# A change to a kernel

A Trainium2 kernel in raw Bass. Each change is traced through the code before it is run; then its result is given, and at the end why.

## The inputs

From the reference program:

~~~python
D_MODEL = 1024
BATCH = 1
SEQ = 512
DEPTH = 1
ROPE_THETA = 500000.0
NORM_EPS = 1e-6
BLOCK_Q = 128
MLA_HEADS = 8
MLA_NOPE_DIM = 64
MLA_ROPE_DIM = 32
MLA_QK_DIM = MLA_NOPE_DIM + MLA_ROPE_DIM
MLA_V_DIM = 64
MLA_Q_RANK = 384
MLA_KV_RANK = 256
MLA_WIDTH = MLA_HEADS * MLA_V_DIM
DIFF_HEADS = 4
DIFF_HEAD_DIM = 64
DIFF_V_DIM = 2 * DIFF_HEAD_DIM
DIFF_ROT_DIM = DIFF_HEAD_DIM // 4
DIFF_QK_WIDTH = DIFF_HEADS * 2 * DIFF_HEAD_DIM
DIFF_WIDTH = DIFF_HEADS * DIFF_V_DIM
N_BRANCHES = 2
IN_SIZES = (MLA_Q_RANK, MLA_KV_RANK, MLA_ROPE_DIM, DIFF_QK_WIDTH, DIFF_QK_WIDTH, DIFF_WIDTH, N_BRANCHES * D_MODEL)
IN_WIDTH = MLA_Q_RANK + MLA_KV_RANK + MLA_ROPE_DIM + 2 * DIFF_QK_WIDTH + DIFF_WIDTH + N_BRANCHES * D_MODEL
FFN_HIDDEN = ((-(-8 * D_MODEL // 3) + 255) // 256) * 256
CHUNK = 64
EPS = 1e-6
ATT_HEADS = 16
ATT_KV_HEADS = 2
HEAD_DIM = 64
ATT_GROUP = ATT_HEADS // ATT_KV_HEADS
ATT_WIDTH = ATT_HEADS * HEAD_DIM
KV_WIDTH = ATT_KV_HEADS * HEAD_DIM
def setup_inputs(seed=0):
    out = dict(first_inputs(seed))
    for name, value in second_inputs(seed + 1).items():
        if name != "x":
            out[name + "_2"] = value
    return out
def setup_inputs(seed=0):
    import zlib
    import numpy as np
    out = dict(_drawn_inputs(seed))
    spreads = {}
    factors = {'norm_mix_g': 3.063,
     'b_gate': 3.195,
     'mla_q_norm_g': 8.0,
     'mla_kv_norm_g': 8.0,
     'diff_lambda_k1': 8.0,
     'diff_lambda_q2': 8.0,
     'diff_subln_g': 6.647,
     'norm_ffn_g': 3.972,
     'norm_final_g': 2.842,
     'norm_g_2': 3.021,
     'b_merge_2': 24.562,
     'att_sinks_2': 64.0,
     'sg_b_2': 2.905,
     'sg_ln_g_2': 8.0,
     'sg_ln_b_2': 29.666}
    for name, (base, spread) in spreads.items():
        noise = np.random.default_rng([zlib.crc32(name.encode()), seed]).standard_normal(out[name].shape)
        drawn = base * np.exp(spread * noise) if base else spread * noise
        out[name] = __import__('jax').numpy.asarray(drawn.astype(out[name].dtype))
    for name, factor in factors.items():
        out[name] = (out[name] * factor).astype(out[name].dtype)
    return out
~~~

## The kernel

This version passes the check below. Parts that the changes do not touch are left out, as marked.

~~~python
import math
from contextlib import ExitStack
import concourse.bass as bass
from concourse import mybir
ALU = mybir.AluOpType
ACT = mybir.ActivationFunctionType
AX = mybir.AxisListType
F32 = mybir.dt.float32
F32R = mybir.dt.float32r
I32 = mybir.dt.int32
P = 128
S = 512
TT = S // P
D = 1024
KD = D // P
UNIT = 2048
EPS = 1e-6
NEG = -1e30
MH, MN, MR, MV = 8, 64, 32, 64
MQ = MN + MR
QR, KVR = 384, 256
LAT = QR + KVR + MR
DH, DD, DV = 4, 64, 128
FF = 2816
KF = FF // P
LAMBDA_INIT = 0.8 - 0.6 * math.exp(0.0)
AH, AG, AD = 16, 2, 64
CHUNK = 64
ROWS = [("norm_mix_g", 8), ("b_gate", 16), ("mla_q_norm_g", 3), ("mla_kv_norm_g", 2), ("diff_subln_g", 1),
# ... lines 30 to 33 left out
NROWS = sum(c for _, c in ROWS)
COUNTS = [("lat", 3), ("dv", 2), ("qn", 2), ("qp", 1), ("kn", 2), ("mv", 1), ("dk", 2), ("dq", 2),
# ... lines 36 to 43 left out
NU = _u
DOWN_K = (2, 4, 4, 4, 4, 4)
WIDE = {"lat": 2, "mv": 1, "dv": 2, "out": 2, "down": 6, "vs": 2, "wo": 2}
GROUP, PLACE, FULL = [], [], {}
_g = _first = 0
for _n, _c in COUNTS:
    for _i in range(_c):
        _per = 0 if (_n, _i) == ("lat", 2) else WIDE.get(_n, 0)
        _at = _i % _per if _per else 0
        GROUP.append(_g)
# ... lines 54 to 61 left out
def group_of(u):
    return GROUP[u]
def window_head(i, e):
    return 4 * (i // 2) + i % 2 + 2 * e
ACT_FREED = ([group_of(U0[n]) + i for n in ("dk", "dq") for i in range(2)]
# ... lines 67 to 69 left out
             + [group_of(U0[n]) + i for n in ("za", "ga", "gs") for i in range(4)])
LAG = 3
class Stream:
    def __init__(self, first, per, weights):
        self.first, self.per = first, per
        total, begins = sum(per), [sum(per[:i]) for i in range(len(per))]
        self.cuts = [total * sum(weights[:p]) // sum(weights) for p in range(len(weights) + 1)]
        def step_of(n):
            return next(p for p in range(len(weights)) if self.cuts[p + 1] > n)
        self.begins = begins
        self.banks = {}
        self.starts = {}
        for i, (n0, n) in enumerate(zip(begins, per)):
            self.starts.setdefault(step_of(n0), []).append(first + i)
            for m in range(2):
                self.banks.setdefault(step_of(n0 + (m + 1) * n // 2 - 1) + 1, []).append((first + i, m))
    def started(self, p):
        return self.starts.get(p, ())
    def pieces(self, p):
        a, b = self.cuts[p], self.cuts[p + 1]
        return [(self.first + i, max(a, n0) - n0, min(b, n0 + n) - n0)
                for i, (n0, n) in enumerate(zip(self.begins, self.per)) if a < b and n0 < b and a < n0 + n]
MLA_STEPS = 4 * MH + LAG
MLA_STREAM = Stream(U0["dk"], [48] * 4, [0, 0, 1] + [2] * (MLA_STEPS - 3))
DIFF_STEPS = 4 * DH + LAG + 4
DIFF_STREAM = Stream(U0["gate_m"] + 1, [24, 48, 24, 48, 24, 48, 24, 48],
                     [2] * 4 * DH + [4] * LAG + [5, 5, 5, 0])
WIN_PIECES = 32
WIN_STEPS = WIN_PIECES + LAG + 2
WIN_STREAM = Stream(U0["zs"], [48] * 4, [1] * WIN_STEPS)
def act_freed(g, m):
    return 2 * sum(a < g for a in ACT_FREED) + m + 1
def dve_freed(g, m):
    return 2 * (g - sum(a < g for a in ACT_FREED)) + m + 1
def scaled_when(t, n, by_dve, by_act):
    d, a = 3 * (n - 1), 2 * (n - 1)
    return (((by_dve, d + 1),), ((by_act, a + 1),), ((by_dve, d + 2),), ((by_dve, d + 3), (by_act, a + 2)))[t]
def freed(u, m):
    return dve_freed(group_of(u) + m // 2, m % 2)
def first_full(g):
    return FULL[g, 0][1]
def build(nc, A):
    with ExitStack() as ctx:
        def sem(name):
            return ctx.enter_context(nc.semaphore(name))
        def sems(names):
            return [sem(n) for n in names.split()]
        def keep(name, shape, dt=F32):
            return ctx.enter_context(nc.sbuf_tensor(name, shape, dt))
        def overlay(*tensors):
            with ExitStack() as sub:
                return [sub.enter_context(nc.sbuf_tensor(n, s, d)) for n, s, d in tensors]
# ... lines 122 to 140 left out
        (x_in, x_sc, rows, lamv, pos_i, pos_i2, pos_f, rt) = overlay(
            ("x_in", [P, TT, D], F32), ("x_sc", [P, TT, D], F32), ("rows", [P, P], F32), ("lamv", [P, 4, DD], F32),
            ("pos_i", [P, S], I32), ("pos_i2", [P, S], I32), ("pos_f", [P, 2, S], F32), ("rt", [P, 4, S], F32))
        (qm, km, vm, dk, dv, om_hi, om_lo, prob, qd) = overlay(
            ("qm", [P, MH, S], F32), ("km", [P, MH, S], F32), ("vm", [P, TT, MH * MV], F32), ("dk", [P, DH, S], F32),
            ("dv", [P, TT, S], F32), ("om_hi", [P, 4, S], F32R), ("om_lo", [P, 4, S], F32R), ("prob", [P, 4, S], F32),
            ("qd", [P, 2 * DH, S], F32R))
        (kd_hi, kd_lo, gates, _, od) = overlay(
            ("kd_hi", [P, 2 * DH, S], F32R), ("kd_lo", [P, 2 * DH, S], F32R), ("gates", [P, 8, S], F32),
            ("pad_od", [P, 16, S], F32), ("od", [P, DH, 2, S], F32R))
        (gates_b,) = overlay(("gates_b", [P, 8, S], F32))
# ... lines 152 to 157 left out
        with ExitStack() as b2:
            def b2keep(name, shape, dt=F32):
                return b2.enter_context(nc.sbuf_tensor(name, shape, dt))
            def b2share(*tensors):
                with ExitStack() as sub:
                    return [sub.enter_context(nc.sbuf_tensor(n, s, d)) for n, s, d in tensors]
# ... lines 164 to 177 left out
        ps_mm = ctx.enter_context(nc.psum_tensor("ps_mm", [P, 4, S], F32))
        ps_s = ctx.enter_context(nc.psum_tensor("ps_s", [P, 2, S], F32))
        ps_t = ctx.enter_context(nc.psum_tensor("ps_t", [P, S], F32))
        ps_o = ctx.enter_context(nc.psum_tensor("ps_o", [P, S], F32))
        def side_bank(k):
            return (ps_s[:, 0, :], ps_s[:, 1, :], ps_t[:, :], ps_o[:, :])[k % 4]
        at = [0]
        def cut(n):
            at[0] += n
            assert at[0] <= 384
            return small[:, at[0] - n:at[0]]
# ... lines 189 to 215 left out
        nope_kept, qp_roped, q_spread = sems("nope_kept qp_roped q_spread")
        d_swapped, d_roped, qd_hi_made, qd_lo_made, kd_hi_made, kd_lo_made = sems(
            "d_swapped d_roped qd_hi_made qd_lo_made kd_hi_made kd_lo_made")
        (s_full, max_made, exp_made, p_ready, t_full, pt_made, pv_done, o_hi_made, o_free) = sems(
            "s_full max_made exp_made p_ready t_full pt_made pv_done o_hi_made o_free")
        (diff_s_full, diff_max_made, diff_exp_made, diff_p_ready, diff_t_full, diff_pt_made, diff_pv_done,
         diff_rinv_made) = sems(
# ... lines 223 to 238 left out
        def chunks(ap):
            return ap.rearrange("a (k p) n -> p (a k) n", p=P)
# ... lines 241 to 246 left out
        C_DQ, C_DK, C_DV = LAT, LAT + 512, LAT + 1024
        C_G = LAT + 1536
        C2 = {"q2": 0, "kv2": 1024, "za": 1280, "u2": 2304, "vs": 3328, "zs": 4352, "ga": 5376, "gs": 6400}
        def unit_source(u):
# ... lines 251 to 254 left out
            def wide(m, c, at, ks=(4, 4)):
                k0 = sum(ks[:at])
                return m[:, k0:k0 + ks[at], c:c + 512], ks[at], 512
# ... lines 258 to 282 left out
            if name in ("dq", "dk"):
                b = {"dq": C_DQ, "dk": C_DK}[name]
                return w_in[:, :, b + c0:b + c0 + w], 8, w
            if name == "mrg_d":
# ... lines 287 to 291 left out
        def slot(t, s, k, w):
            return t[:, s, 0:k * w].rearrange("p (k n) -> p k n", k=k)
        block = ctx.enter_context(nc.Block())
        @block.sync
        def _(sp):
            def load(u, s, src, k, w):
                dst = slot(stage, s, k, w)
                if len(src.shape) == 4:
                    dst = dst.rearrange("p k (h e) -> p k h e", h=src.shape[2])
                    for kk in range(k):
                        sp.dma_start(dst[:, kk], src[:, kk]).then_inc(w_landed[s], 16)
                else:
                    sp.dma_start(dst, src).then_inc(w_landed[s], 16)
            def straight(u):
                if u >= 2:
                    sp.wait_ge(w_lo_made, u - 1)
                load(u, u % 2, *unit_source(u))
# ... lines 309 to 317 left out
            for i, name in enumerate(("diff_lambda_q1", "diff_lambda_k1", "diff_lambda_q2", "diff_lambda_k2")):
                sp.dma_start(lamv[:, i, :], A[name].broadcast_to([P, DD])).then_inc(lam_landed, 16)
            sp.dma_start(sinkb, A["att_sinks_2"].broadcast_to([P, AH])).then_inc(sink_landed, 16)
            for u in range(1, U0["out"]):
# ... lines 322 to 362 left out
        def landed_count(u):
            def dmas(v):
                return 3 if U0["qn"] <= v < U0["kn"] else 2 if U0["kn"] <= v < U0["dk"] else 1
            return 16 * sum(dmas(v) for v in range(u % 2, u + 1, 2))
        @block.gpsimd
        def _(pool):
# ... lines 369 to 384 left out
            G = nc.gpsimd
            linked = [4]
            def linked_after(ins):
                linked[0] += 1
                ins.then_inc(pool_chain, 1)
                pool.wait_ge(pool_chain, linked[0])
            for n in range(2 * DH):
                dst = dk[:, n, :] if n < DH else dq[:, n % 2, :]
                t = tmp[:, n % 2, :]
                pool.wait_ge(d_swapped, n + 1)
# ... lines 395 to 416 left out
        def _(act):
            def hi(u):
                s = u % 2
                src, k, w = unit_source(u)
                act.wait_ge(w_landed[s], landed_count(u))
                if u >= 2:
                    act.wait_ge(w_used, u - 1)
                nc.scalar.activation(w_hi[:, s, 0:k * w], stage[:, s, 0:k * w], ACT.Copy).then_inc(w_hi_made, 1)
            def bank(u, b):
                g, m = group_of(u) + b // 2, b % 2
                by, count = FULL[g, m]
                if by == "first":
                    act.wait_ge(first_bank_full, count)
                else:
                    act.wait_ge(w_used, count)
                return ps_mm[:, 2 * (g % 2) + m, :]
            def hi_half(u, h):
                s = u % 2
                src, k, w = unit_source(u)
                act.wait_ge(w_landed[s], landed_count(u))
                if u >= 2:
                    act.wait_ge(w_used, u - 1)
                n = k * w // 2
                ins = nc.scalar.activation(w_hi[:, s, h * n:(h + 1) * n], stage[:, s, h * n:(h + 1) * n], ACT.Copy)
                if h:
                    ins.then_inc(w_hi_made, 1)
            def squares(src, out, acc, signal):
                nc.scalar.activation(out, src, ACT.Square, accum_out=acc).then_inc(signal, 1)
            def norm_hi_chunk(row, base, k):
                act.wait_ge(norm_turned, base + k + 1)
                nc.scalar.activation(act_hi[:, k, :], side_bank(k), ACT.Copy,
                                     scale=col[:, ROW0[row] + k:ROW0[row] + k + 1]).then_inc(norm_hi, 1)
            def norm_hi_chunks(row, base):
                for k in range(KD):
                    norm_hi_chunk(row, base, k)
            def gate_bank(u, m, c):
                nc.scalar.activation((gates, gates_b)[c // 8][:, c % 8, :], bank(u, m), ACT.Tanh, scale=0.5,
                                     bias=hcol[:, ROW0["b_gate"] + c:ROW0["b_gate"] + c + 1]).then_inc(bank_free_act, 1)
            def diff_bank(u, m):
                n = 2 * (u - U0["dk"]) + m
                if n < DH:
                    nc.scalar.activation(dk[:, n, :], bank(u, m), ACT.Copy).then_inc(bank_free_act, 1)
                else:
                    if n >= DH + 2:
                        act.wait_ge(qd_lo_made, 2 * (n - DH - 1))
                    nc.scalar.activation(dq[:, n % 2, :], bank(u, m), ACT.Copy, scale=DD ** -0.5
                                         ).then_inc(bank_free_act, 1)
            def diff_q_hi(hd):
                act.wait_ge(d_roped, DH + hd + 1)
                for e in range(2):
                    rr = slice(e * DD, e * DD + DD)
                    nc.scalar.activation(qd[rr, 2 * hd + e, :], dq[rr, hd % 2, :], ACT.Copy).then_inc(qd_hi_made, 1)
            def diff_k_hi(hd):
                act.wait_ge(d_roped, hd + 1)
                act.wait_ge(s_full, 4 * MH)
                for e in range(2):
                    for half in range(2):
                        nc.scalar.activation(kd_hi[half * DD:half * DD + DD, 2 * hd + e, :], dk[e * DD:e * DD + DD, hd, :],
                                             ACT.Copy).then_inc(kd_hi_made, 1)
            def scale_tiles(out, src, c0=0, signal=norm_scaled_act):
                for t, n in ((1, D), (3, D // 2)):
                    nc.scalar.activation(out[:, t, 0:n], src[:, t, 0:n], ACT.Copy, scale=rstd[:, c0 + t:c0 + t + 1]
                                         ).then_inc(signal, 1)
            def half_scale(m, made, out, src, signal):
                act.wait_ge(rstd_made, made)
                t, n = ((1, D), (3, D // 2))[m]
                nc.scalar.activation(out[:, t, 0:n], src[:, t, 0:n], ACT.Copy, scale=rstd[:, t:t + 1]
                                     ).then_inc(signal, 1)
            def part_squares(i, t, kind, src, out, signal):
                c = 8 * kind + 4 * i + t
                squares(src[:, t, 512 * i:512 * i + 512], out, part[:, c:c + 1], signal)
            for t in range(TT):
                act.wait_ge(x_landed[t], 16)
                squares(x_in[:, t, :], x_sc[:, t, :], ssq[:, t:t + 1], norm_squared)
            act.wait_ge(rstd_made, 1)
            scale_tiles(x_sc, x_in)
            act.wait_ge(cols_made, 1)
            act.wait_ge(w_landed[0], landed_count(0))
            for k in range(KD):
                if k < 4:
                    cc = slice(512 * k, 512 * k + 512)
                    ins = nc.scalar.activation(w_hi[:, 0, cc], stage[:, 0, cc], ACT.Copy)
                if k == 3:
                    ins.then_inc(w_hi_made, 1)
# ... lines 501 to 517 left out
                act.wait_ge(lat_squared, 2 * t + 2)
            hi(5)
            for i in range(5):
                row = ROW0["mla_q_norm_g"] + i
                act.wait_ge(lat_turned, i + 1)
                nc.scalar.activation(lt_hi[:, i, :], side_bank(i), ACT.Copy, scale=col[:, row:row + 1]
                                     ).then_inc(lat_hi, 1)
            def spread_q(h):
                if h % 4 == 0:
                    act.wait_ge(qp_roped, h // 4 + 1)
                nc.scalar.activation(qm[MN:MQ, h, :], prob[32 * (h % 4):32 * (h % 4) + 32, 2 + h // 4, :],
                                     ACT.Copy).then_inc(q_spread, 1)
            for u in range(U0["qn"] + 1, U0["dk"] + 1):
                hi(u)
                v = u - 1
                if v < U0["qp"] or U0["kn"] <= v < U0["mv"]:
                    dst, i, scale = (qm, v - U0["qn"], MQ ** -0.5) if v < U0["qp"] else (km, v - U0["kn"], 1.0)
                    for m in range(2):
                        nc.scalar.activation(dst[0:MN, 4 * i + 2 * m + 1, :], bank(v, m)[MN:P, :],
                                             ACT.Copy, scale=scale).then_inc(nope_kept, 1)
                if v == U0["kn"] + 1 or v == U0["mv"]:
                    for h in range(2 * (v - U0["kn"]) - 2, 2 * (v - U0["kn"])):
                        spread_q(h)
            NP = 4 * MH
            for p in range(MLA_STEPS + DH):
                if p > LAG and (p - LAG - 1) % 4 == 3 and p - LAG - 1 < NP:
                    h = (p - LAG - 1) // 4
                    rr = slice((h % 2) * MV, (h % 2) * MV + MV)
                    act.wait_ge(pv_done, p - LAG)
                    nc.scalar.activation(om_hi[rr, h // 2, :], ps_o[rr, :], ACT.Copy).then_inc(o_hi_made, 1)
                if LAG <= p < NP + LAG:
                    q = p - LAG
                    n = P * (q % 4 + 1)
                    act.wait_ge(t_full, q + 1)
                    if q >= 2:
                        act.wait_ge(pv_done, q - 1)
                    nc.scalar.activation(pt[:, q % 2, 0:n], ps_t[:, 0:n], ACT.Copy).then_inc(pt_made, 1)
                if p < NP:
                    n = P * (p % 4 + 1)
                    act.wait_ge(max_made, p + 1)
                    if p in (2, 3):
                        act.wait_ge(q_spread, 4 * (p - 1))
                    if p >= 4:
                        act.wait_ge(t_full, p - 3)
                    nc.scalar.activation(prob[:, p % 4, 0:n], ps_s[:, p % 2, 0:n], ACT.Exp,
                                         bias=nmax[:, p % 4:p % 4 + 1],
                                         accum_out=rsum[:, p % 4:p % 4 + 1]).then_inc(exp_made, 1)
                if p < 2:
                    spread_q(4 + 2 * p)
                    spread_q(5 + 2 * p)
                for u, m in MLA_STREAM.banks.get(p, ()):
                    diff_bank(u, m)
                for u, m in MLA_STREAM.banks.get(p - 2, ()):
                    if u >= U0["dq"]:
                        diff_q_hi(2 * (u - U0["dq"]) + m)
                if NP + LAG <= p < NP + LAG + DH:
                    diff_k_hi(p - NP - LAG)
                for h in range(2):
                    for u in MLA_STREAM.started(p - 1 - h):
                        hi_half(u + 1, h)
                if p == MLA_STEPS + 1:
                    hi(U0["gate_m"] + 1)
            for m in range(2):
                gate_bank(U0["gate_m"], m, m)
            NP = 4 * DH
            for p in range(DIFF_STEPS + 1):
                hd, r = (p - LAG - 4) // 4, (p - LAG - 4) % 4
                if 0 <= hd < DH and r == 0:
                    act.wait_ge(diff_pv_done, 4 * hd + 4)
                    act.wait_ge(diff_rinv_made, hd + 1)
                    if hd:
                        act.wait_ge(o_turned, hd)
                    for t in range(TT):
                        c = 4 * (hd % 2) + t
                        nc.scalar.activation(o_sb[:, t * P:(t + 1) * P], ps_o[:, t * P:(t + 1) * P], ACT.Copy,
                                             scale=diff_rinv[:, c:c + 1]).then_inc(o_copied, 1)
                if 0 <= hd < DH and r == 3:
                    act.wait_ge(o_turned, hd + 1)
                    nc.scalar.activation(od[:, hd, 0, :], ps_t[:, :], ACT.Copy,
                                         scale=col[:, ROW0["diff_subln_g"]:ROW0["diff_subln_g"] + 1]
                                         ).then_inc(od_hi_made, 1)
                if LAG <= p < NP + LAG:
# ... lines 600 to 602 left out
                    if q >= 2:
                        act.wait_ge(diff_pv_done, q - 1)
                    nc.scalar.activation(pt[:, q % 2, 0:n], ps_t[:, 0:n], ACT.Copy).then_inc(diff_pt_made, 1)
                if p < NP:
                    n = P * (p % 4 + 1)
# ... lines 608 to 617 left out
                if 0 <= hd < DH and r == 0:
                    for t in range(TT):
                        act.wait_ge(o_copied, 4 * hd + t + 1)
                        squares(o_sb[:, t * P:(t + 1) * P], o_sq[:, t * P:(t + 1) * P], diff_ssq[:, t:t + 1], o_squared)
                for u, m in DIFF_STREAM.banks.get(p, ()):
                    i = u - U0["gate_m"]
                    if u >= U0["gate_b"]:
                        gate_bank(u, m, 8 + m)
                    elif i % 2 == 0:
                        if i == 4 and m == 0:
                            act.wait_ge(kd_lo_made, 4 * DH)
                        gate_bank(u, m, i + m)
                for u in DIFF_STREAM.started(p):
# ... lines 631 to 635 left out
            for c in range(-1, 8):
                if c % 2 and c < 7:
                    hi(U0["mrg_d"] + (c + 1) // 2 + 1)
                if c >= 0:
                    act.wait_ge(merged, c + 1)
                    nc.scalar.activation(act_hi[:, c, :], gates[:, c, :], ACT.Copy, scale=0.5).then_inc(merged_hi, 1)
            def hi_at(u, s, count, k, w):
                act.wait_ge(w_landed[s], count)
                act.wait_ge(w_used, u - 1)
                nc.scalar.activation(w_hi[:, s, 0:k * w], stage[:, s, 0:k * w], ACT.Copy).then_inc(w_hi_made, 1)
            uf = U0["ffn"]
            gf = group_of(uf)
# ... lines 648 to 661 left out
            with act.Fori(0, KF // 2) as j:
# ... lines 663 to 674 left out
                for m in range(2):
                    act.wait_ge(bank_free, j * 2 + freed(uf + 1, m))
                    nc.scalar.activation(h_hi[:, bass.ds(j * 2 + m, 1), :], sl[:, m:m + 1, :], ACT.Copy
                                         ).then_inc(h_hi_made, 1)
            ud = U0["down"]
# ... lines 680 to 695 left out
            for i in range(4):
                for m in range(2):
# ... lines 698 to 701 left out
                    for e in range(2):
                        rr = slice(e * AD, e * AD + AD)
                        nc.scalar.activation(q_split[rr, 2 * n + e, :], prob2[rr, m, :], ACT.Copy
                                             ).then_inc(q2_hi_made, 1)
            def z_bank(u, m):
                if u > U0["zs"]:
                    act.wait_ge(bank_free, freed(u - 1, m))
                nc.scalar.activation(tmp[:, m, :], bank(u, m), ACT.Tanh, scale=0.5
                                     ).then_inc(z_tanh, 1)
            act.wait_ge(k_roped, 1)
            for g in range(AG):
                for e in range(2):
                    nc.scalar.activation(k_hi[e * AD:e * AD + AD, g, :], kv[g * AD:g * AD + AD, 1, :], ACT.Copy
                                         ).then_inc(k_hi_made, 1)
            for i in range(4):
# ... lines 717 to 720 left out
            NP = WIN_PIECES
            for p in range(WIN_STEPS + 1):
                if LAG <= p < NP + LAG:
# ... lines 724 to 727 left out
                    if q // 8:
                        nc.scalar.activation(pt2[:, q % 2, :], ps_t[:, :], ACT.Copy).then_inc(win_pt_made, 1)
                    else:
                        nc.scalar.activation(pt2[:, q % 2, :].rearrange("p (e n) -> p e n", e=2)[:, :, P:2 * P],
                                             ps_t[:, :].rearrange("p (e n) -> p e n", e=2)[:, :, P:2 * P], ACT.Copy
                                             ).then_inc(win_pt_made, 1)
                if p < NP:
# ... lines 735 to 745 left out
                if p >= 1 and (p - 1) % 4 == 3 and p - 1 < NP:
                    act.wait_ge(sink_diff, (p - 1) // 4 + 1)
                    nc.scalar.activation(esink, dsink, ACT.Exp).then_inc(sink_exp, 1)
                for u, m in WIN_STREAM.banks.get(p, ()):
                    z_bank(u, m)
                for h in range(2):
                    for u in WIN_STREAM.started(p - 1 - h):
                        hi_half(u + 1, h)
            for i in range(4):
# ... lines 755 to 762 left out
                for c in (2 * i, 2 * i + 1):
                    nc.scalar.activation(at_hi[:, c, :], gz[:, c, :], ACT.Copy).then_inc(at_hi_made, 1)
            for i in range(4):
                u = U0["vs"] + i
# ... lines 767 to 777 left out
            def sig_bank(u, m, dst, c, row):
                nc.scalar.activation(dst[:, c, :], bank(u, m), ACT.Sigmoid,
                                     bias=col[:, row:row + 1]).then_inc(bank_free_act, 1)
# ... lines 781 to 789 left out
            for g in range(8):
# ... lines 791 to 793 left out
                act.wait_ge(mix_gated, g + 1)
                nc.scalar.activation(at_hi[:, g, :], tmp[:, g % 2, :], ACT.Copy).then_inc(sg_hi_made, 1)
                sig_bank(u, m, gu, g, ROW0["b_merge_2"] + 8 + g)
            for i in range(4):
                u = U0["sgo"] + i
                hi(u + 1)
                for m in range(2):
                    c = 2 * i + m
                    act.wait_ge(y_sum, c + 1)
                    nc.scalar.activation(act_hi[:, c, :], gu[:, c, :], ACT.Copy).then_inc(y_hi_made, 1)
            for i in range(4):
                u = U0["wo"] + i
# ... lines 806 to 815 left out
        def _(dve):
            V = nc.vector
            chain = [0]
            def link(ins):
                chain[0] += 1
                ins.then_inc(dve_chain, 1)
                return chain[0]
            def after(n):
                dve.wait_ge(dve_chain, n)
            def lo(u):
                s = u % 2
                src, k, w = unit_source(u)
                dve.wait_ge(w_hi_made, u + 1)
                V.tensor_tensor(w_lo[:, s, 0:k * w], stage[:, s, 0:k * w], w_hi[:, s, 0:k * w].bitcast(F32),
                                ALU.subtract).then_inc(w_lo_made, 1)
            def lo_half(u, h):
                s = u % 2
                src, k, w = unit_source(u)
                dve.wait_ge(w_hi_made, u + 1)
                n = k * w // 2
                ins = V.tensor_tensor(w_lo[:, s, h * n:(h + 1) * n], stage[:, s, h * n:(h + 1) * n],
                                      w_hi[:, s, h * n:(h + 1) * n].bitcast(F32), ALU.subtract)
                if h:
                    ins.then_inc(w_lo_made, 1)
            def bank(u, b):
                g, m = group_of(u) + b // 2, b % 2
                by, count = FULL[g, m]
                if by == "first":
                    dve.wait_ge(first_bank_full, count)
                else:
                    dve.wait_ge(w_used, count)
                return ps_mm[:, 2 * (g % 2) + m, :]
# ... lines 848 to 860 left out
            def rsqrt(n, scale, made=None, c0=0):
                after(link(V.tensor_scalar(var[:, c0:c0 + n], ssq[:, c0:c0 + n], scale, EPS, ALU.mult, ALU.add)))
                rsqrt_of(n, made, c0)
            def add_parts(kinds=1):
                after(link(V.tensor_reduce(ssq[:, 0:4 * kinds],
                                           part[:, 0:8 * kinds].rearrange("p (c i t) -> p c t i", c=kinds, i=2),
                                           AX.X, ALU.add)))
            def half_norm(m, signal, due, made, out, src, scaled):
                dve.wait_ge(signal, due)
                after(link(V.tensor_reduce(ssq[:, 2 * m:2 * m + 2],
                                           part[:, 0:8].rearrange("p (i t) -> p t i", i=2)[:, 2 * m:2 * m + 2, :],
                                           AX.X, ALU.add)))
                rsqrt(2, 1.0 / D, made, 2 * m)
                for t, n in (((0, 0),), ((2, 0), (3, D // 2)))[m]:
                    V.tensor_scalar(out[:, t, n:D], src[:, t, n:D], rstd[:, t:t + 1], None, ALU.mult
                                    ).then_inc(scaled, 1)
            def norm_lo_chunk(row, base, k):
                dve.wait_ge(norm_hi, base + k + 1)
                V.scalar_tensor_tensor(out=act_lo[:, k, :], in0=side_bank(k),
                                       scalar=col[:, ROW0[row] + k:ROW0[row] + k + 1],
                                       in1=act_hi[:, k, :].bitcast(F32), op0=ALU.mult, op1=ALU.subtract
                                       ).then_inc(norm_lo, 1)
            def norm_lo_chunks(row, base):
                for k in range(KD):
                    norm_lo_chunk(row, base, k)
            def token_rows(ap, w):
                return ap[:, 0:2 * w].rearrange("p (t n) -> p t n", t=2)
# ... lines 888 to 898 left out
            def scale_tiles(out, src, c0=0, signal=norm_scaled):
                for t, n in ((0, 0), (2, 0), (3, D // 2)):
                    V.tensor_scalar(out[:, t, n:D], src[:, t, n:D], rstd[:, c0 + t:c0 + t + 1], None, ALU.mult
                                    ).then_inc(signal, 1)
# ... lines 903 to 905 left out
            for k in range(KD):
                dve.wait_ge(norm_hi, k + 1)
                if k < 4:
                    cc = slice(512 * k, 512 * k + 512)
                    ins = V.tensor_tensor(w_lo[:, 0, cc], stage[:, 0, cc], w_hi[:, 0, cc].bitcast(F32), ALU.subtract)
                if k == 3:
                    ins.then_inc(w_lo_made, 1)
# ... lines 913 to 918 left out
            def angles(n, table_row, pos):
# ... lines 920 to 929 left out
                after(link(V.tensor_scalar(kk, ang, 1.0 / two_pi, magic, ALU.mult, ALU.add)))
                after(link(V.tensor_scalar(kk, kk, magic, None, ALU.subtract)))
                prev = ang
                for c in (c1, c2, c3, c4):
                    after(link(V.scalar_tensor_tensor(out=r, in0=kk, scalar=-c, in1=prev, op0=ALU.mult, op1=ALU.add)))
                    prev = r
                after(link(V.tensor_scalar(r, r, 3.1415925, -3.1415925, ALU.min, ALU.max)))
                V.scalar_tensor_tensor(out=ar, in0=r, scalar=-1.0, in1=r, op0=ALU.mult, op1=ALU.max
                                       ).then_inc(angle_ready, 1)
            dve.wait_ge(pos_landed, 16)
# ... lines 940 to 942 left out
            def keep_latents(u):
                if u == 1:
                    for t in range(TT):
                        V.tensor_copy(lat[:, t, 0:512], bank(u, t)).then_inc(bank_free, 1)
                else:
                    for m in range(2):
                        V.tensor_copy(lat[:, 2 * m:2 * m + 2, 512:LAT], token_rows(bank(u, m), LAT - 512)
                                      ).then_inc(bank_free, 1)
            lo(2)
            dve.wait_ge(lam_exp, 1)
            after(link(V.tensor_tensor(neglam, lexp[:, 1:2], lexp[:, 0:1], ALU.subtract)))
            link(V.tensor_scalar(neglam, neglam, LAMBDA_INIT, None, ALU.subtract))
            angles(1, 1, pos_f[:, 0, :])
            keep_latents(1)
# ... lines 957 to 971 left out
            for i in range(5):
                row = ROW0["mla_q_norm_g"] + i
                dve.wait_ge(lat_hi, i + 1)
                V.scalar_tensor_tensor(out=lt_lo[:, i, :], in0=side_bank(i), scalar=col[:, row:row + 1],
                                       in1=lt_hi[:, i, :].bitcast(F32), op0=ALU.mult, op1=ALU.subtract
                                       ).then_inc(lat_lo, 1)
            swap16 = [i ^ 16 for i in range(32)]
            swap8 = [i ^ 8 if i < 16 else i for i in range(32)]
            dve.wait_ge(lat_turned, 6)
            rr = slice(MN, MQ)
            src = side_bank(5)[MN:MQ, :]
            t = tmp[rr, 1, :]
            after(link(V.stream_shuffle(t, src, swap16)))
            after(link(V.tensor_tensor(t, t, rope_m[rr, 1, :], ALU.mult)))
            after(link(V.tensor_tensor(tmp[rr, 0, :], src, rope_m[rr, 0, :], ALU.mult)))
            after(link(V.tensor_tensor(tmp[rr, 0, :], tmp[rr, 0, :], t, ALU.add)))
            for h in range(MH):
                V.tensor_copy(km[MN:MQ, h, :], tmp[rr, 0, :]).then_inc(kpe_spread, 1)
            dve.wait_ge(sincos_made, 3)
            for t in range(TT):
                V.tensor_copy(dv[:, t, :], bank(U0["dv"] + 1, t)).then_inc(bank_free, 1)
            dve.wait_ge(kpe_spread, MH)
            def rope_bank(u, m, dst, tab, swap, scale=1.0, signal=None, count=None):
                src = bank(u, m)
# ... lines 996 to 1011 left out
                for m in range(2):
                    if u == U0["qp"]:
                        rope_bank(u, m, prob[:, 2 + m, :], rope_m, swap16, MQ ** -0.5, qp_roped, m + 1)
                        if m == 0:
                            lo(u + 2)
                        continue
                    src = bank(u, m)
                    if u < U0["qp"]:
                        i = u - U0["qn"]
                        dve.wait_ge(nope_kept, 2 * i + m + 1)
                        V.tensor_scalar(qm[0:MN, 4 * i + 2 * m, :], src[0:MN, :], MQ ** -0.5, None, ALU.mult
                                        ).then_inc(bank_free, 1)
                    else:
                        i = u - U0["kn"]
                        dve.wait_ge(nope_kept, 4 + 2 * i + m + 1)
                        V.tensor_copy(km[0:MN, 4 * i + 2 * m, :], src[0:MN, :]).then_inc(bank_free, 1)
            for t in range(TT):
                V.tensor_copy(vm[:, t, :], bank(U0["mv"], t)).then_inc(bank_free, 1)
            def diff_q_lo(hd):
                for e in range(2):
                    rr, other = slice(e * DD, e * DD + DD), slice((1 - e) * DD, (1 - e) * DD + DD)
                    dve.wait_ge(qd_hi_made, 2 * hd + e + 1)
                    V.tensor_tensor(qd[other, 2 * hd + e, :], dq[rr, hd % 2, :], qd[rr, 2 * hd + e, :].bitcast(F32),
                                    ALU.subtract).then_inc(qd_lo_made, 1)
            def diff_k_lo(hd):
                for e in range(2):
                    rr = slice(e * DD, e * DD + DD)
                    for half in range(2):
                        dve.wait_ge(kd_hi_made, 4 * hd + 2 * e + 2)
                        V.tensor_tensor(kd_lo[half * DD:half * DD + DD, 2 * hd + e, :], dk[rr, hd, :],
                                        kd_hi[rr, 2 * hd + e, :].bitcast(F32), ALU.subtract).then_inc(kd_lo_made, 1)
            NP = 4 * MH
            for p in range(MLA_STEPS + DH):
                if p < NP:
                    n = P * (p % 4 + 1)
                    b = p % 4
                    dve.wait_ge(s_full, p + 1)
                    if p >= 4:
                        dve.wait_ge(exp_made, p - 3)
                    V.tensor_reduce(nmax[:, b:b + 1], ps_s[:, p % 2, 0:n], AX.X, ALU.max, negate=True
                                    ).then_inc(max_made, 1)
                if p > LAG and (p - LAG - 1) % 4 == 3 and p - LAG - 1 < NP:
                    h = (p - LAG - 1) // 4
                    rr = slice((h % 2) * MV, (h % 2) * MV + MV)
                    dve.wait_ge(o_hi_made, h + 1)
                    V.tensor_tensor(om_lo[rr, h // 2, :], ps_o[rr, :], om_hi[rr, h // 2, :].bitcast(F32), ALU.subtract
                                    ).then_inc(o_free, 1)
                if 1 <= p <= NP:
                    q = p - 1
                    n = P * (q % 4 + 1)
                    b = q % 4
                    dve.wait_ge(exp_made, q + 1)
                    after(link(V.reciprocal(rinv[:, b:b + 1], rsum[:, b:b + 1])))
                    V.tensor_scalar(prob[:, b, 0:n], prob[:, b, 0:n], rinv[:, b:b + 1], None, ALU.mult
                                    ).then_inc(p_ready, 1)
                if p < 2:
                    lo_half(U0["dk"], p)
                for u, m in MLA_STREAM.banks.get(p, ()):
                    n = 2 * (u - U0["dk"]) + m
                    dve.wait_ge(bank_free_act, act_freed(group_of(u), m))
                    if n >= 2:
                        dve.wait_ge(d_roped, n - 1)
                    V.stream_shuffle(tmp[:, n % 2, :], dk[:, n, :] if n < DH else dq[:, n % 2, :], swap8
                                     ).then_inc(d_swapped, 1)
                for u, m in MLA_STREAM.banks.get(p - 2, ()):
                    if u >= U0["dq"]:
                        diff_q_lo(2 * (u - U0["dq"]) + m)
                if NP + LAG <= p < NP + LAG + DH:
                    diff_k_lo(p - NP - LAG)
                for h in range(2):
                    for u in MLA_STREAM.started(p - 3 - h):
                        lo_half(u + 1, h)
                if p == MLA_STEPS + 1:
                    lo(U0["gate_m"] + 1)
            def gated(u, m, c, gate_unit):
                dve.wait_ge(bank_free_act, act_freed(group_of(gate_unit), m))
                g = (gates, gates_b)[c // 8][:, c % 8, :]
                V.scalar_tensor_tensor(out=g, in0=g, scalar=1.0, in1=bank(u, m),
                                       op0=ALU.add, op1=ALU.mult).then_inc(bank_free, 1)
            NP = 4 * DH
            for p in range(DIFF_STEPS + 1):
                hd, r = (p - LAG - 4) // 4, (p - LAG - 4) % 4
                if 0 <= hd < DH and r == 3:
                    dve.wait_ge(od_hi_made, hd + 1)
                    V.scalar_tensor_tensor(out=od[:, hd, 1, :], in0=ps_t[:, :],
                                           scalar=col[:, ROW0["diff_subln_g"]:ROW0["diff_subln_g"] + 1],
                                           in1=od[:, hd, 0, :].bitcast(F32), op0=ALU.mult, op1=ALU.subtract
                                           ).then_inc(od_made, 1)
                if p < NP:
                    n = P * (p % 4 + 1)
                    for e in range(2):
                        b = 2 * (p % 4) + e
                        dve.wait_ge(diff_s_full, 2 * p + e + 1)
                        if p >= 4:
                            dve.wait_ge(diff_exp_made, 2 * (p - 4) + e + 1)
                        V.tensor_reduce(nmax[:, b:b + 1], ps_s[:, e, 0:n], AX.X, ALU.max, negate=True
                                        ).then_inc(diff_max_made, 1)
                if 1 <= p <= NP:
# ... lines 1110 to 1122 left out
                if 0 <= hd < DH and r == 2:
                    dve.wait_ge(diff_rstd_made, hd + 1)
                    for t in range(TT):
                        V.tensor_scalar(o_sb[:, t * P:t * P + P], o_sb[:, t * P:t * P + P], diff_rstd[:, t:t + 1], None,
                                        ALU.mult).then_inc(o_scaled, 1)
                for u, m in DIFF_STREAM.banks.get(p, ()):
                    i = u - U0["gate_m"]
                    if u < U0["gate_b"] and i % 2:
# ... lines 1131 to 1135 left out
            for c in range(-1, 8):
                if c >= 0:
# ... lines 1138 to 1142 left out
                    V.scalar_tensor_tensor(out=act_lo[:, c, :], in0=gates[:, c, :], scalar=0.5,
                                           in1=act_hi[:, c, :].bitcast(F32), op0=ALU.mult, op1=ALU.subtract
                                           ).then_inc(merged_lo, 1)
                if c % 2 and c < 7:
                    lo(U0["mrg_d"] + (c + 1) // 2 + 1)
            def add_residual(t, ps, n0):
                r = res[:, t, n0:n0 + 512]
                return V.tensor_tensor(r, ps, r, ALU.add)
            def lo_at(u, s, k, w):
                dve.wait_ge(w_hi_made, u + 1)
                V.tensor_tensor(w_lo[:, s, 0:k * w], stage[:, s, 0:k * w], w_hi[:, s, 0:k * w].bitcast(F32),
                                ALU.subtract).then_inc(w_lo_made, 1)
            uf = U0["ffn"]
            gf = group_of(uf)
# ... lines 1157 to 1168 left out
            with dve.Fori(0, KF // 2) as j:
                lo_at(j * 2 + (uf + 1), (uf + 1) % 2, 8, 256)
                lo_at(j * 2 + (uf + 2), uf % 2, 8, 256)
                for m in range(2):
# ... lines 1173 to 1180 left out
                    V.tensor_tensor(h_lo[:, bass.ds(j * 2 + m, 1), :], sl[:, m:m + 1, :],
                                    h_hi[:, bass.ds(j * 2 + m, 1), :].bitcast(F32), ALU.subtract
                                    ).then_inc(h_lo_made, 1)
            ud = U0["down"]
            dve.wait_ge(gf_landed, 16)
            for i in range(1, 13):
                lo(ud + i)
                for t in range(TT if i % 6 == 0 else 0):
                    n = i // 6 - 1
                    cc = slice(512 * n, 512 * n + 512)
                    add_residual(t, bank(ud + i - 1, t), 512 * n).then_inc(bank_free, 1)
                    dve.wait_ge(bank_free, freed(ud + i - 1, t))
# ... lines 1193 to 1202 left out
            def q_rests(n):
                for e in range(2):
                    rr, other = slice(e * AD, e * AD + AD), slice((1 - e) * AD, (1 - e) * AD + AD)
                    dve.wait_ge(q2_hi_made, 2 * n + e + 1)
                    V.tensor_tensor(q_split[other, 2 * n + e, :], prob2[rr, n % 2, :],
                                    q_split[rr, 2 * n + e, :].bitcast(F32), ALU.subtract).then_inc(q2_lo_made, 1)
            dve.wait_ge(norm_turned, 3 * KD)
            for i in range(4):
# ... lines 1211 to 1224 left out
            def z_bank(u, m, c, n):
                dve.wait_ge(z_tanh, n + 1)
                V.scalar_tensor_tensor(out=gu[:, c, :], in0=tmp[:, m, :], scalar=1.0, in1=bank(u, m), op0=ALU.add,
                                       op1=ALU.mult).then_inc(bank_free, 1)
            for i in range(4):
                u = U0["za"] + i
                lo(u + 1)
                if i == 0:
                    dve.wait_ge(v_turned, 1)
                    V.tensor_copy(v2[:, :, :], ps_t[:, :].rearrange("p (t n) -> p t n", t=TT)).then_inc(v2_made, 1)
                    for g in range(AG):
                        dve.wait_ge(k_hi_made, 2 * g + 2)
                        for e in range(2):
                            V.tensor_tensor(k_lo[e * AD:e * AD + AD, g, :], kv[g * AD:g * AD + AD, 1, :],
                                            k_hi[g * AD:g * AD + AD, g, :].bitcast(F32), ALU.subtract
                                            ).then_inc(k_lo_made, 1)
                V.scalar_tensor_tensor(out=res[:, i, :], in0=res[:, i, :], scalar=rstd[:, i:i + 1], in1=gf_b[:, :],
# ... lines 1242 to 1250 left out
            NP = WIN_PIECES
# ... lines 1252 to 1323 left out
            def layer_norm(t):
                c0 = link(V.tensor_scalar(vs[:, t, :], vs[:, t, :], mean[:, t:t + 1], rstd[:, t:t + 1], ALU.subtract,
                                          ALU.mult))
                after(c0)
                after(link(V.tensor_tensor(vs[:, t, :], vs[:, t, :], lng_b[:, :], ALU.mult)))
                V.tensor_tensor(vs[:, t, :], vs[:, t, :], lnb_b[:, :], ALU.add).then_inc(vs_normed, 1)
# ... lines 1330 to 1345 left out
            for g in range(8):
# ... lines 1347 to 1356 left out
                dve.wait_ge(sg_hi_made, g + 1)
                V.tensor_tensor(at_lo[:, g, :], tb, at_hi[:, g, :].bitcast(F32), ALU.subtract).then_inc(sg_lo_made, 1)
            for i in range(4):
                u = U0["sgo"] + i
# ... lines 1361 to 1385 left out
        def _(pe):
            T = nc.tensor
            PASSES = ((0, 0), (0, 1), (1, 0))
            def bank_due(g, m):
                if g >= 2:
                    if g - 2 in ACT_FREED:
                        pe.wait_ge(bank_free_act, act_freed(g - 2, m))
                    else:
                        pe.wait_ge(bank_free, dve_freed(g - 2, m))
# ... lines 1395 to 1459 left out
            def straight(u, kind, acts, a=0, b=None, chunk_waits=None, w_by_chunk=False):
                src, k, w = unit_source(u)
                g = group_of(u)
                unit(u, u % 2, g % 2, lambda m: bank_due(g, m), kind, k, w, acts, a, b,
                     chunk_waits=chunk_waits, w_by_chunk=w_by_chunk)
            def stream(st, p, acts):
                for u, a, b in st.pieces(p):
                    straight(u, "F", acts(u), a, b)
            def keep_warm(n):
                for _ in range(n):
                    T.matmul(ps_o[:, :], ident_r[:, :], window_r[:, :, :].rearrange("p e n -> p (e n)"),
                             start=True, stop=True)
# ... lines 1472 to 1516 left out
            pe.wait_ge(bank_free, freed(U0["mv"] - 1, 1))
            pe.wait_ge(kpe_spread, MH)
            NP = 4 * MH
            for p in range(MLA_STEPS):
                if p < NP:
# ... lines 1522 to 1529 left out
                    T.matmul(sb_[:, n - P:n], ident_r[:, :], causal_r[:, :], start=False, stop=True
                             ).then_inc(s_full, 1)
                q = p - LAG
                if q >= 0:
# ... lines 1534 to 1554 left out
            pe.wait_ge(bank_free, freed(U0["dv"] + 1, 3))
            pe.wait_ge(o_free, MH)
            om = (om_hi, om_lo)
            NP = 4 * DH
            for p in range(DIFF_STEPS):
                if p < NP:
                    h, t = p // 4, p % 4
                    n = P * (t + 1)
                    for e in range(2):
                        if p >= 1:
                            pe.wait_ge(diff_exp_made, 2 * (p - 1) + e + 1)
                        if t == 0 and e == 0:
                            pe.wait_ge(qd_lo_made, 2 * h + 2)
                            pe.wait_ge(kd_lo_made, 4 * h + 4)
                        for k in (kd_hi, kd_lo):
                            T.matmul(ps_s[:, e, 0:n], qd[:, 2 * h + e, t * P:(t + 1) * P], k[:, 2 * h + e, 0:n],
# ... lines 1571 to 1619 left out
                    def due(m):
                        if h == 0:
                            pe.wait_ge(bank_free_act, j * 2 + (act_freed(gf, m) - 2))
                        else:
                            pe.wait_ge(bank_free, j * 2 + (freed(uf + 1, m) - 2))
# ... lines 1625 to 1650 left out
            NP = WIN_PIECES
# ... lines 1652 to 1730 left out
_INS = ["x", "positions", "norm_mix_g", "w_in", "b_gate", "mla_q_norm_g", "mla_w_uq", "mla_kv_norm_g", "mla_w_ukv",
# ... lines 1732 to 1749 left out
def kernel(**inputs):
# ... lines 1751 to 1755 left out
    for name in _INS:
        a = np.ascontiguousarray(inputs[name])
        arrays[f"in_{name}"] = a
        aps[name] = nc.dram_tensor(f"in_{name}", a.shape, mybir.dt.from_np(a.dtype), kind="ExternalInput").ap()
    arrays["rope_freq"] = rope_frequencies()
    aps["rope_freq"] = nc.dram_tensor("rope_freq", (P, 2), F32, kind="ExternalInput").ap()
    aps["out"] = nc.dram_tensor("out", (1, S, D), F32, kind="ExternalOutput").ap()
# ... lines 1763 to 1766 left out
~~~

## The check

Each version is built for the chip and then run in the instruction-level simulator with its race detector on. The run must end, and the outputs must be finite and agree with the reference within bounds. A version can fail by a data race, a semaphore race, a deadlock, NaN or inf, wrong values, a read of memory that it has not written, or a refusal by the build. The simulator fills memory that was never written with NaN and refuses most reads of bytes that still belong to an earlier tile. The race detector takes semaphore waits and drains, with what follows from them, as order. Queue order serves between TensorE's matmuls and transposes, except in the row-tile case below; on another engine it does not order a compute instruction's write after an earlier compute instruction's read, whatever the distance. It also counts as data races, when nothing orders them, two engines on one PSUM bank and 32-partition quadrant, reads included; two matmuls from different row tiles of one tiling mode into one bank and quadrant; and two Pool instructions in which different Q7 cores both read or both write the same 16 partitions, the cores being counted from each operand's start partition. A wait on an engine's compute instruction covers its earlier compute instructions. Most reads of SBUF or PSUM bytes last written under another tensor's name are refused, padding included.

## Change 1, to the kernel above

~~~diff
--- before.py
+++ after.py
@@ -91,6 +91,10 @@
                 for i, (n0, n) in enumerate(zip(self.begins, self.per)) if a < b and n0 < b and a < n0 + n]
 MLA_STEPS = 4 * MH + LAG
 MLA_STREAM = Stream(U0["dk"], [48] * 4, [0, 0, 1] + [2] * (MLA_STEPS - 3))
+SPLIT_AT = {12 + i: [(0, i)] for i in range(4)}
+SPLIT_AT.update({18 + i: [(1, i)] for i in range(4)})
+SPLIT_AT.update({25 + i: [(2, i)] for i in range(4)})
+SPLIT_AT[MLA_STEPS] = [(3, i) for i in range(4)]
 DIFF_STEPS = 4 * DH + LAG + 4
 DIFF_STREAM = Stream(U0["gate_m"] + 1, [24, 48, 24, 48, 24, 48, 24, 48],
                      [2] * 4 * DH + [4] * LAG + [5, 5, 5, 0])
@@ -466,13 +470,13 @@
                 for e in range(2):
                     rr = slice(e * DD, e * DD + DD)
                     nc.scalar.activation(qd[rr, 2 * hd + e, :], dq[rr, hd % 2, :], ACT.Copy).then_inc(qd_hi_made, 1)
-            def diff_k_hi(hd):
+            def diff_k_hi(hd, piece):
+                e = piece // 2
+                half = (piece % 2) ^ e
                 act.wait_ge(d_roped, hd + 1)
-                act.wait_ge(s_full, 4 * MH)
-                for e in range(2):
-                    for half in range(2):
-                        nc.scalar.activation(kd_hi[half * DD:half * DD + DD, 2 * hd + e, :], dk[e * DD:e * DD + DD, hd, :],
-                                             ACT.Copy).then_inc(kd_hi_made, 1)
+                act.wait_ge(s_full, 8 * hd + 8)
+                nc.scalar.activation(kd_hi[half * DD:half * DD + DD, 2 * hd + e, :], dk[e * DD:e * DD + DD, hd, :],
+                                     ACT.Copy).then_inc(kd_hi_made, 1)
             def scale_tiles(out, src, c0=0, signal=norm_scaled_act):
                 for t, n in ((1, D), (3, D // 2)):
                     nc.scalar.activation(out[:, t, 0:n], src[:, t, 0:n], ACT.Copy, scale=rstd[:, c0 + t:c0 + t + 1]
@@ -539,7 +543,7 @@
                     for h in range(2 * (v - U0["kn"]) - 2, 2 * (v - U0["kn"])):
                         spread_q(h)
             NP = 4 * MH
-            for p in range(MLA_STEPS + DH):
+            for p in range(MLA_STEPS + 3):
                 if p > LAG and (p - LAG - 1) % 4 == 3 and p - LAG - 1 < NP:
                     h = (p - LAG - 1) // 4
                     rr = slice((h % 2) * MV, (h % 2) * MV + MV)
@@ -570,8 +574,8 @@
                 for u, m in MLA_STREAM.banks.get(p - 2, ()):
                     if u >= U0["dq"]:
                         diff_q_hi(2 * (u - U0["dq"]) + m)
-                if NP + LAG <= p < NP + LAG + DH:
-                    diff_k_hi(p - NP - LAG)
+                for hd, piece in SPLIT_AT.get(p, ()):
+                    diff_k_hi(hd, piece)
                 for h in range(2):
                     for u in MLA_STREAM.started(p - 1 - h):
                         hi_half(u + 1, h)
@@ -1033,15 +1037,15 @@
                     dve.wait_ge(qd_hi_made, 2 * hd + e + 1)
                     V.tensor_tensor(qd[other, 2 * hd + e, :], dq[rr, hd % 2, :], qd[rr, 2 * hd + e, :].bitcast(F32),
                                     ALU.subtract).then_inc(qd_lo_made, 1)
-            def diff_k_lo(hd):
-                for e in range(2):
-                    rr = slice(e * DD, e * DD + DD)
-                    for half in range(2):
-                        dve.wait_ge(kd_hi_made, 4 * hd + 2 * e + 2)
-                        V.tensor_tensor(kd_lo[half * DD:half * DD + DD, 2 * hd + e, :], dk[rr, hd, :],
-                                        kd_hi[rr, 2 * hd + e, :].bitcast(F32), ALU.subtract).then_inc(kd_lo_made, 1)
+            def diff_k_lo(hd, piece):
+                e = piece // 2
+                half = (piece % 2) ^ e
+                rr = slice(e * DD, e * DD + DD)
+                dve.wait_ge(kd_hi_made, 4 * hd + 2 * e + 1)
+                V.tensor_tensor(kd_lo[half * DD:half * DD + DD, 2 * hd + e, :], dk[rr, hd, :],
+                                kd_hi[rr, 2 * hd + e, :].bitcast(F32), ALU.subtract).then_inc(kd_lo_made, 1)
             NP = 4 * MH
-            for p in range(MLA_STEPS + DH):
+            for p in range(MLA_STEPS + 3):
                 if p < NP:
                     n = P * (p % 4 + 1)
                     b = p % 4
@@ -1076,8 +1080,8 @@
                 for u, m in MLA_STREAM.banks.get(p - 2, ()):
                     if u >= U0["dq"]:
                         diff_q_lo(2 * (u - U0["dq"]) + m)
-                if NP + LAG <= p < NP + LAG + DH:
-                    diff_k_lo(p - NP - LAG)
+                for hd, piece in SPLIT_AT.get(p, ()):
+                    diff_k_lo(hd, piece)
                 for h in range(2):
                     for u in MLA_STREAM.started(p - 3 - h):
                         lo_half(u + 1, h)
~~~

### Trace

1. Hunks in order.
 - Module level: new table `SPLIT_AT`: steps 12..15 map to (0, 0..3), 18..21 to (1, 0..3), 25..28 to (2, 0..3), and 35 (`MLA_STEPS`) to all four pieces of head 3.
 - ScalarE `diff_k_hi(hd, piece)`: one copy dk to kd_hi per call. Wait lowered from `s_full` 32 to `8 * hd + 8`; `half = (piece % 2) ^ e`.
 - ScalarE loop length: 39 to 38 steps.
 - ScalarE call site: table driven.
 - VectorE `diff_k_lo(hd, piece)`: one subtract, with its wait lowered from `4 * hd + 2 * e + 2` to `4 * hd + 2 * e + 1`.
 - VectorE loop length and call site: the same changes.

2. Which bytes are now written early? The two overlay calls start at one base. qm is 8*512*4 = 16384 bytes per partition, and so are km, kd_hi and kd_lo. Hence kd_hi[:, n] lies exactly on qm[:, n], and kd_lo[:, n] on km[:, n]. After them gates (16 KiB) lies on vm (8 KiB) and dk (8 KiB), so gates 4..7 lie on dk heads 0..3.

3. Are qm heads 2hd and 2hd+1 finished when kd_hi overwrites them? Scores run four steps per head, one `s_full` each (VectorE waits `s_full, p + 1`; n = P*(p%4+1)). The score operands are in partly omitted lines; the printed `h = (p - LAG - 1) // 4` fixes the head order. Head 0 pair: heads 0, 1 end at p=7, count 8 = 8*0+8. Pair 1: heads 2, 3 end at count 16. Pair 2: 24. Pair 3: 32. Each threshold is exact. The increment sits on the last matmul of the step, and the Trainium skill states that matmuls start and complete in program order, so earlier reads are covered. PE moving on to head 2 meanwhile touches other slices.

4. Is kd_lo over km also ordered after PE? VectorE waits only on `kd_hi_made`. Count 4hd+2e+1 comes from a ScalarE copy issued after `act.wait_ge(s_full, 8 * hd + 8)`, so the order follows transitively for both e. The same chain carries `d_roped, hd + 1`, so the dk read sees the roped value.

5. Does the lowered VectorE wait cover the kd_hi rows it reads? It reads `kd_hi[rr, 2 * hd + e, :]`, rows of half e. Piece 0: e=0, half 0. Piece 1: e=0, half 1. Piece 2: e=1, half 1^0... precisely (2%2)^1 = 1. Piece 3: (3%2)^1 = 0. The matching half is the first of each pair: counts 4hd+1 and 4hd+3, equal to 4hd+2e+1. Together the pieces write all four half-by-e blocks. The XOR order makes the weaker count sufficient, and both SBUF inputs start in one quadrant.

6. Who covers the unwaited kd_hi piece 3 for PE? Formerly `kd_lo_made` 4h+4 implied `kd_hi_made` 4h+4; now it implies only 4h+3. PE reads kd_hi[:, 2h+1], including rows 0..63 from count 4h+4. The other wait is `qd_lo_made, 2 * h + 2`, which implies `qd_hi_made` 2h+2 from ScalarE. Its issue step has to be compared, so the stream is computed: weights sum to 65, cuts[p] = 192*(2p-5)//65 for p>=3.
 - dk banks: n=23 in step 6, bank step 7; n=47, step 11; n=71, step 15; n=95, step 19.
 - dq banks: 119 gives 23; 143 gives 27; 167 gives 31; 191 gives 35.
 - `diff_q_hi` runs two steps later: 25, 29, 33, 37.
 kd_hi pieces end at 15, 21, 28, 35. Each precedes its head's qd copy: 15<25, 21<29, 28<33, 35<37. A wait on an engine's compute instruction covers its earlier compute instructions, so `pe.wait_ge(qd_lo_made, 2 * h + 2)` orders piece 3 for every h.

7. Is gates over dk still safe against piece 3's read? Before gates 4, ScalarE waits `kd_lo_made, 4 * DH`, which covers `kd_hi_made` only to 15. The sixteenth copy reads dk[64:128, 3, :], and ScalarE queue order alone does not order its later write. The stream for gates: weights sum to 59, total 288; unit i=4 begins at 96, first bank ends at 119, in step 12, so gates 4 comes at step 13. By then ScalarE has waited `diff_pv_done, q - 1` with q=10. PE passed `diff_exp_made` waits to reach those PV matmuls, and those increments come from ScalarE instructions later than the sixteenth copy. The loop ScalarE to PE to ScalarE closes it. VectorE's reads of dk are covered by all sixteen `kd_lo_made`.

8. Do gates 0, 1 over vm change? They follow the loop; ScalarE at p=35 has waited `pv_done` 32 for the last head. That line is untouched.

9. Does the shorter range drop work? Largest bank key is 35, so p-2 needs p=37, the last of range(38). Step 36 still holds `hi` and `lo` of gate_m+1. The last `started` is 27, needing VectorE p=31. Head 3's pieces sit at 35. Nothing is dropped: 4*4 = 16 increments on each semaphore, matching `4 * DH`.

10. Can the new waits deadlock? At p=12 ScalarE has already met `max_made` 13, so `s_full` 8 holds. `d_roped` 1 comes from a bank swapped at step 7; head 1 at 11 against 18; head 2 at 15 against 25; head 3 at 19 against 35. VectorE swaps all of these before reaching the matching waits. Pool's body is partly omitted, but its printed wait is `d_swapped, n + 1`, unchanged. VectorE at p=12 waits `kd_hi_made` 1; ScalarE in step 12 before that needs `max_made` 13 (VectorE's first act of step 12), `t_full` 10 and `pv_done` 8, depending on `p_ready` from VectorE's step 10. At p=25 both engines take the qd item before the k piece, so order agrees. At p=35 ScalarE needs `pv_done` 32 and `qd_lo_made` 4, the latter from VectorE step 29. No cycle.

11. Do the semaphore counts stay unambiguous? `kd_hi_made` is incremented only by ScalarE and `kd_lo_made` only by VectorE in the shown lines, in ascending head order on both sides. Each wait value is met by one increment.

12. Any write after write with qm's or km's own writers? `spread_q` ends at p=1 and ScalarE waits `q_spread` 8 at p=3. The nope and positional writes on VectorE precede PE's reads: PE waits `kpe_spread, MH` and `bank_free` before scores. The new writes follow PE. Reads of kd_hi in VectorE land on bytes written as kd_hi, and PE reads both tensors after all four blocks of each head exist, so no byte keeps the name qm or km.

13. Weighing: no fault remains. The riskiest access is PE's read of kd_hi rows 0..63 of slice 2h+1, no longer implied by `kd_lo_made`; it is closed by `pe.wait_ge(qd_lo_made, 2 * h + 2)` through the later qd copies, most narrowly for h=3 (step 35 before 37). The values computed are unchanged. The forecast is a pass, with residual doubt for the omitted score and Pool lines.

Verdict before the run: it passes the check (chance of passing: 92 in 100).

### Result

The version passed the check. It also gave the right result on a Trainium2 chip.

## Why change 1 passed

A near version deadlocked:

~~~text
DeadlockException: Deadlock detected!
simulate(): machine quiescent with 11 timeline(s) still parked — deadlock:
  Core 0: DVE waits for ACT, ACT waits for DVE.
  The program has branches, so an instruction said to be still to come may never run.
  Core 0: DVE is stuck at I-2437 (TensorTensor, kernel.py:1043): kd_hi_made (Sem156) is 3 and must be >= 4. ACT I-744 (Activation, kernel.py:477) would add 1, but comes 4 instructions after I-738, where ACT is stuck; 12 more instructions would add to it.
[cut]
~~~

From that version to this one:

~~~diff
--- before.py
+++ after.py
@@ -472,5 +472,6 @@
                     nc.scalar.activation(qd[rr, 2 * hd + e, :], dq[rr, hd % 2, :], ACT.Copy).then_inc(qd_hi_made, 1)
             def diff_k_hi(hd, piece):
-                e, half = piece // 2, piece % 2
+                e = piece // 2
+                half = (piece % 2) ^ e
                 act.wait_ge(d_roped, hd + 1)
                 act.wait_ge(s_full, 8 * hd + 8)
@@ -1038,7 +1039,8 @@
                                     ALU.subtract).then_inc(qd_lo_made, 1)
             def diff_k_lo(hd, piece):
-                e, half = piece // 2, piece % 2
+                e = piece // 2
+                half = (piece % 2) ^ e
                 rr = slice(e * DD, e * DD + DD)
-                dve.wait_ge(kd_hi_made, 4 * hd + 2 * e + 1 + max(e, half))
+                dve.wait_ge(kd_hi_made, 4 * hd + 2 * e + 1)
                 V.tensor_tensor(kd_lo[half * DD:half * DD + DD, 2 * hd + e, :], dk[rr, hd, :],
                                 kd_hi[rr, 2 * hd + e, :].bitcast(F32), ALU.subtract).then_inc(kd_lo_made, 1)
~~~

The riskiest spot is the third piece of heads 0 to 2, because `SPLIT_AT` now gives their pieces separate steps. In the near version, piece 2 had e=1, half=0, and waited for 0+2+1+1 = 4. It reads rows 64–127 of kd_hi slice 1, which only piece 3 (half=1) wrote, so the 4 was needed. VectorE reached it at p=14. ScalarE issues piece 3 at p=15, after an Exp that waits `max_made` 16, and VectorE gives that only in its own step 15. The message agrees: `kd_hi_made` is 3 and must be >= 4, and I-744 would add 1 but comes after the stuck I-738, likely that Exp.

Here `half = (piece % 2) ^ e` makes piece 2 write half 1, the rows that both e=1 subtracts read, and `dve.wait_ge(kd_hi_made, 4 * hd + 2 * e + 1)` asks for 3, given in the same step. The rule, from the code: a wait may ask only for what the other engine issues without needing this engine's later steps.

The weaker count leaves the fourth copy outside `kd_lo_made`. `pe.wait_ge(qd_lo_made, 2 * h + 2)` covers it through ScalarE's later qd copies, since the check lets a wait on an engine's compute instruction cover its earlier compute instructions.

The trace in hindsight. The forecast was right. Step 5 decided it: the half that VectorE reads is written first in each pair, so 4hd+1 and 4hd+3 suffice. Step 6 closed the fourth copy; its recount gives pieces ending at 15, 21, 28, 35 against qd copies at 25, 29, 33, 37. Step 10 walked steps 12, 25 and 35 but not 14, where the near version stopped; step 5's counts close it, since piece 2 supplies 3 in that same step. Steps 3, 7, 10 and 12 lean on left-out score, exponential, Pool and PE lines. The pass settles those doubts for the simulator; the chip run shows a right result there.

To carry over. When a block of cross-engine copies is split over pipeline steps, check for each piece which rows its reader takes and that the awaited count is issued by that same step; then check that readers relying on the old, stronger count still have a wait covering the last copy.
